# A change to a kernel

A Trainium2 kernel in Tile for eight cores. Each change is traced through the code before it is run; then its result is given, and at the end why.

## The inputs

From the reference program:

~~~python
D_MODEL = 1024
BATCH = 1
SEQ = 1024
DEPTH = 1
CHUNK = 64
EPS = 1e-6
GDN_HEADS = 4
GDN_DK = 128
GDN_DV = 128
GDN_CONV = 4
ATT_HEADS = 8
ATT_DH = 64
ATT_BAND = 9
REL_CLIP = 128
D_FF = 2816
FFN_CONV = 3
KEY_A = GDN_HEADS * GDN_DK
VAL_A = GDN_HEADS * GDN_DV
WIDTH_B = ATT_HEADS * ATT_DH
IN_SIZES = (KEY_A, KEY_A, VAL_A, VAL_A, GDN_HEADS, GDN_HEADS,
            WIDTH_B, WIDTH_B, WIDTH_B, D_MODEL, D_MODEL)
IN_SPLITS = tuple(sum(IN_SIZES[:i + 1]) for i in range(len(IN_SIZES) - 1))
D_IN = sum(IN_SIZES)
CONV_A = 2 * KEY_A + VAL_A
kernel_name = "hybrid_gdn_bandattn_convffn"
_drawn_inputs = setup_float32
def setup_float32(seed: int = 0) -> dict:
    key = jax.random.key(0)
    ks = jax.random.split(key, 20)
    f32 = jnp.float32
    nrm = lambda k, shape, s: jax.random.normal(k, shape, f32) * s
    gain = lambda k, shape: 1.0 + 0.02 * jax.random.normal(k, shape, f32)
    dt = jnp.exp(jax.random.uniform(ks[4], (DEPTH, GDN_HEADS), f32, np.log(1e-3), np.log(1e-1)))
    return {
        "x": nrm(ks[0], (BATCH, SEQ, D_MODEL), 1.0),
        "norm_mix_w": gain(ks[1], (DEPTH, D_MODEL)),
        "w_in": nrm(ks[2], (DEPTH, D_MODEL, D_IN), D_MODEL ** -0.5),
        "conv_qkv_w": nrm(ks[3], (DEPTH, GDN_CONV, CONV_A), GDN_CONV ** -0.5),
        "a_log": jnp.log(jax.random.uniform(ks[5], (DEPTH, GDN_HEADS), f32, 1.0, 16.0)),
        "dt_bias": dt + jnp.log(-jnp.expm1(-dt)),
        "gdn_norm_w": gain(ks[6], (DEPTH, GDN_DV)),
        "w_branch_a": nrm(ks[7], (DEPTH, VAL_A, D_MODEL), VAL_A ** -0.5),
        "w_branch_b": nrm(ks[8], (DEPTH, WIDTH_B, D_MODEL), WIDTH_B ** -0.5),
        "rel_bias": nrm(ks[9], (DEPTH, ATT_HEADS, 2 * REL_CLIP + 1), 0.5),
        "w_out": nrm(ks[10], (DEPTH, D_MODEL, D_MODEL), D_MODEL ** -0.5),
        "norm_ffn_w": gain(ks[11], (DEPTH, D_MODEL)),
        "w_up": nrm(ks[12], (DEPTH, D_MODEL, 2 * D_FF), D_MODEL ** -0.5),
        "conv_ffn_w": nrm(ks[13], (DEPTH, FFN_CONV, 2 * D_FF), FFN_CONV ** -0.5),
        "conv_ffn_b": nrm(ks[14], (DEPTH, 2 * D_FF), 0.02),
        "w_down": nrm(ks[15], (DEPTH, D_FF, D_MODEL), D_FF ** -0.5),
        "norm_final_w": gain(ks[16], (D_MODEL,)),
    }
def setup_float32(seed=0):
    import zlib
    import numpy as np
    out = dict(_drawn_inputs(seed))
    spreads = {}
    factors = {'norm_mix_w': 4.481,
     'gdn_norm_w': 7.719,
     'norm_ffn_w': 13.458,
     'conv_ffn_b': 13.927,
     'norm_final_w': 8.202,
     'rel_bias': 3.069}
    for name, (base, spread) in spreads.items():
        noise = np.random.default_rng([zlib.crc32(name.encode()), seed]).standard_normal(out[name].shape)
        drawn = base * np.exp(spread * noise) if base else spread * noise
        out[name] = __import__('jax').numpy.asarray(drawn.astype(out[name].dtype))
    for name, factor in factors.items():
        out[name] = (out[name] * factor).astype(out[name].dtype)
    return out
def setup_inputs():
    return {k: jnp.asarray(v).astype(jnp.bfloat16) for k, v in setup_float32(0).items()}
~~~

## The kernel

This version passes the check below.

~~~python
import numpy as np
import ml_dtypes
import concourse.bass as bass
from concourse import mybir
BF = mybir.dt.bfloat16
F32 = mybir.dt.float32
ACT = mybir.ActivationFunctionType
ALU = mybir.AluOpType
AX = mybir.AxisListType
GROUPS = [list(range(8))]
EPS = 1e-6
def input_shard_spec():
    return {}
def _constants():
    i = np.arange(128)
    a, b = i[:, None], i[None, :]
    mats = [
        a == b,
        a + b == 127,
        a <= b,
        a > b,
        np.ones((128, 128)),
        (a > b) & (a // 8 == b // 8),
        (a < b) & (a // 8 == b // 8),
    ]
    for s in (8, 16, 32, 64):
        mats.append(((b // s) % 2 == 1) & (a // s == b // s - 1))
    far = np.zeros((128, 384))
    far[0, :] = 1
    far[1, :64] = 1
    cm = np.zeros((128, 128))
    cm[1, 64:] = -30000.0
    neg = -1e30
    mats += [np.where((a > b) & (a // 8 == b // 8), 0, neg), np.where(a <= b, 0, neg), -1.0 * (a <= b)]
    mats += [far, cm]
    return np.concatenate([np.asarray(m, np.float32) for m in mats], axis=1).astype(ml_dtypes.bfloat16)
def kernel(tc, ins, outs):
    nc = tc.nc
    out = outs[0]
    pid = nc.partition_id()
    half = pid % 2
    head = pid // 2
    hoff = half * 512
    consts_np = _constants()
    cdram = nc.inline_tensor(consts_np, name="cmats")
    sel_np = np.zeros((8, 128, 2), np.float32)
    for r in range(8):
        sel_np[r, :, 0] = r % 2
        sel_np[r, :, 1] = r // 2
    seld = nc.inline_tensor(sel_np, name="coresel")
    scratch = nc.dram_tensor("relscratch", [1, 385], BF)
    from contextlib import ExitStack
    with ExitStack() as es:
        cp = es.enter_context(tc.sbuf_pool(name="cp", bufs=1))
        wp = es.enter_context(tc.sbuf_pool(name="wp", bufs=1))
        ps = es.enter_context(tc.psum_pool(name="ps", bufs=1))
        def T(pool, shape, dt, name, **kw):
            return pool.tile(shape, dt, name=name, **kw)
        def gps(shape=(128, 512), dt=F32):
            return ps.tile(list(shape), dt, name="gmm", tag="g", bufs=2)
        def fps(shape=(128, 512), dt=F32):
            return ps.tile(list(shape), dt, name="fmm", tag="f", bufs=1)
        def mps(shape=(128, 512), dt=F32):
            return ps.tile(list(shape), dt, name="pmm", tag="m", bufs=2)
        def dps(shape=(128, 512), dt=F32):
            return ps.tile(list(shape), dt, name="dmm", tag="d", bufs=2)
        def aps(shape=(128, 512), dt=F32):
            return ps.tile(list(shape), dt, name="amm", tag="a", bufs=1)
        def mm(o, l, r, start, stop):
            return nc.tensor.matmul(o, lhsT=l, rhs=r, start=start, stop=stop, skip_group_check=True)
        def after(later, earlier):
            tc.add_manual_dep(later.ins, earlier.ins.name, mybir.DependencyInfo(mybir.DependencyClass.NoSync, mybir.DependencyReason.DATA), reason="issue order")
        def a2a(dst, src, pattern, stream, rep=False):
            with tc.collective(replica_groups=GROUPS, shared_outs=[dst], sems=1, stream=stream) as cc:
                (r,) = cc.sems
                kw = dict(repeat=pattern) if rep else dict(rearrange=pattern)
                inc = cc.remote_dma_broadcast_einops(dst, src, remote_sem=r, **kw)
                cc.wait_inc(r, inc, acquire=[dst])
        nc.scalar.preload_act_table_set("exp_and_others")
        idt = T(cp, [128, 128], BF, "idt")
        ident = idt[:]
        CM = T(cp, [128, consts_np.shape[1] - 128], BF, "cmat")
        anti = CM[:, 0:128]
        mI = CM[:, 128:256]
        mS = CM[:, 256:384]
        ones = CM[:, 384:512]
        bd = CM[:, 512:640]
        bdT = CM[:, 640:768]
        levT = [CM[:, 768 + 128 * i:896 + 128 * i] for i in range(4)]
        ngA = CM[:, 1280:1408]
        ngT = CM[:, 1408:1536]
        nmI = CM[:, 1536:1664]
        far = CM[:, 1664:2048]
        cmb = T(cp, [128, 128], BF, "cmb")
        early = tc.sbuf_pool(name="early", bufs=1)
        ep = early.__enter__()
        xt = T(ep, [128, 1024], BF, "xt")
        xin = ins["x"][0]
        w_in = ins["w_in"][0].rearrange("(k p) c -> p k c", p=128)
        WGm = [T(ep, [128, 8, 128], BF, f"WG{m}") for m in range(4)]
        WAv = T(ep, [128, 8, 72], BF, "WAv")
        vecA = T(cp, [8, 128], BF, "vecA")
        vecB = T(cp, [12, 128], BF, "vecB")
        vecC = T(cp, [1, 128], BF, "vecC")
        vecF = T(cp, [64, 128], BF, "vecF")
        sel = T(cp, [128, 2], F32, "sel")
        hsc = T(cp, [128, 2], BF, "hsc")
        gate_dma = []
        def sdma(out, in_):
            d = nc.sync.dma_start(out=out, in_=in_)
            if gate_dma:
                after(d, gate_dma[0])
            return d
        def load_wg(m, base):
            return sdma(WGm[m][:], w_in[:, :, bass.ds(base + head * 128, 128)])
        sdma(xt[:], xin[bass.ds(pid * 128, 128), :])
        sdma(idt[:], cdram[:, 0:128])
        sdma(vecA[:], ins["norm_mix_w"][0].rearrange("(k p) -> k p", p=128))
        load_wg(1, 512)
        sdma(WAv[:, :, 64:72], w_in[:, :, 2048:2056])
        sdma(WAv[:, :, 0:64], w_in[:, :, bass.ds(2056 + 1024 + pid * 64, 64)])
        for m in (1, 0, 2):
            sdma(vecB[4 * m:4 + 4 * m, :], ins["conv_qkv_w"][0][:, bass.ds(m * 512 + head * 128, 128)])
        sdma(CM[:, 0:512], cdram[:, 128:640])
        sdma(CM[:, 1280:1664], cdram[:, 1408:1792])
        sdma(hsc[:, 0:1], ins["a_log"][0:1, bass.ds(head, 1)].to_broadcast([128, 1]))
        sdma(hsc[:, 1:2], ins["dt_bias"][0:1, bass.ds(head, 1)].to_broadcast([128, 1]))
        sdma(sel[:], seld[bass.ds(pid, 1), :, :].rearrange("o p c -> (o p) c"))
        sdma(vecC[:], ins["gdn_norm_w"][0:1, :])
        nexp = T(cp, [128, 1], F32, "nexp")
        nc.vector.memset(nexp[:], -0.5)
        apc = tc.sbuf_pool(name="ap", bufs=1, side="right")
        apool = apc.__enter__()
        gpc = tc.sbuf_pool(name="gp", bufs=1, side="right")
        gp = gpc.__enter__()
        warm = T(cp, [128, 512], BF, "warm")
        nc.vector.memset(warm[:], 0.0)
        Sg = T(gp, [128, 256], BF, "Sg0")
        nc.vector.memset(Sg[:, 0:128], 0.0)
        qT = T(apool, [128, 1024], BF, "qT")
        kT = T(apool, [128, 1024], BF, "kT")
        vx = T(apool, [128, 8, 128], BF, "vx")
        nc.vector.memset(qT[64:128, :], 0.0)
        nc.vector.memset(kT[64:128, :], 0.0)
        wps = fps()
        for i in range(9):
            mm(wps[:], warm[:, 0:128], warm[:], True, True)
        vcA = T(cp, [128, 8], F32, "vcA")
        vps = dps((128, 8), BF)
        nc.tensor.transpose(vps[:], vecA[:], ident[0:8, 0:8])
        nc.vector.tensor_copy(out=vcA[:], in_=vps[:])
        hTa = [T(ep, [128, 8, 4, 128], BF, f"hTa{q}") for q in range(2)]
        hs = [T(ep, [128, 4, 128], BF, f"hs{q}") for q in range(2)]
        ssq = T(cp, [128, 4], F32, "ssq")
        sqa = T(ep, [128, 512], BF, "sqa")
        sqb = T(ep, [128, 512], BF, "sqb")
        nc.scalar.activation(out=sqa[:], in_=xt[:, 0:512], func=ACT.Square, accum_out=ssq[:, 0:1])
        nc.vector.scalar_tensor_tensor(out=sqb[:], in0=xt[:, 512:1024], scalar=1.0, in1=xt[:, 512:1024], op0=ALU.mult, op1=ALU.mult, accum_out=ssq[:, 1:2])
        nc.gpsimd.tensor_tensor(out=ssq[:, 2:3], in0=ssq[:, 0:1], in1=ssq[:, 1:2], op=ALU.add)
        nc.gpsimd.tensor_scalar(out=ssq[:, 2:3], in0=ssq[:, 2:3], scalar1=1.0 / 1024, scalar2=EPS, op0=ALU.mult, op1=ALU.add)
        nc.gpsimd.tensor_tensor(out=ssq[:, 3:4], in0=ssq[:, 2:3], in1=nexp[:], op=ALU.pow)
        xs = [T(ep, [128, 512], BF, f"xs{q}") for q in range(2)]
        for q in range(2):
            nc.vector.tensor_scalar(out=xs[q][:], in0=xt[:, q * 512:(q + 1) * 512], scalar1=ssq[:, 3:4], scalar2=None, op0=ALU.mult)
            for e in range(2):
                p = (gps if q == 0 else dps)((128, 2, 128), BF)
                for k in range(2):
                    nc.tensor.transpose(p[:, k, :], xs[q][:, (2 * e + k) * 128:(2 * e + k + 1) * 128], ident)
                for k in range(2):
                    kk = 4 * q + 2 * e + k
                    if e == 0:
                        ea0 = nc.scalar.activation(out=hs[q][:, k, :], in_=p[:, k, :], func=ACT.Copy, scale=vcA[:, kk:kk + 1])
                    else:
                        nc.vector.tensor_scalar(out=hs[q][:, 2 + k, :], in0=p[:, k, :], scalar1=vcA[:, kk:kk + 1], scalar2=None, op0=ALU.mult)
            a2a(hTa[q][:].rearrange("p r k c -> p r (k c)"), hs[q][:].rearrange("p k c -> p (k c)"), "R p f -> S p R f", f"h{q}", rep=True)
        def own(k, lo=0, n=4):
            return hTa[k // 4][:, bass.ds(half * 4 + lo, n), k % 4, :]
        nc.vector.tensor_copy(out=WGm[0][0:1, 0, 0:1], in_=hs[1][0:1, 3, 0:1])
        gate_dma.append(load_wg(0, 0))
        load_wg(2, 1024)
        WA = T(ep, [128, 8, 128], BF, "WA")
        for m in range(2):
            sdma(WA[:, :, m * 64:(m + 1) * 64], w_in[:, :, bass.ds(2056 + m * 512 + pid * 64, 64)])
        sdma(CM[:, 512:1280], cdram[:, 640:1408])
        sdma(CM[:, 1664:], cdram[:, 1792:])
        rel = ins["rel_bias"][0]
        sdma(scratch[:, 0:257], rel[bass.ds(pid, 1), :])
        sdma(scratch[:, 257:385].rearrange("o (a b) -> (o a) b", b=1), rel[bass.ds(pid, 1), 256:257].to_broadcast([128, 1]))
        sdma(cmb[:], cdram[:, consts_np.shape[1] - 128:])
        load_wg(3, 1536)
        BT4 = T(cp, [128, 128], BF, "BT4")
        BT3 = T(cp, [128, 128], BF, "BT3")
        def toep(o):
            v = scratch[0:1, o:o + 128]
            return bass.AP(tensor=v.tensor, offset=v.offset, ap=[[1, 128], [1, 128]])
        sdma(BT4[:], toep(1))
        sdma(BT3[:], toep(129))
        sdma(cmb[0:1, :], scratch[0:1, 257:385])
        btm = nc.gpsimd.memset(BT4[0:64, 0:64], -30000.0)
        Wg = T(ep, [128, 8, 256], BF, "Wg")
        for m in range(2):
            sdma(Wg[:, :, m * 128:(m + 1) * 128], w_in[:, :, bass.ds(3592 + m * 1024 + pid * 128, 128)])
        xown = T(wp, [128, 1024], BF, "xown")
        for h in range(2):
            sdma(xown[h * 64:(h + 1) * 64, :], xin[bass.ds(h * 512 + pid * 64, 64), :])
        wbB = T(wp, [128, 4, 1024], BF, "wbB")
        sdma(wbB[:], ins["w_branch_b"][0].rearrange("(k p) c -> p k c", p=128))
        wbA = T(wp, [128, 4, 1024], BF, "wbA")
        sdma(wbA[:], ins["w_branch_a"][0].rearrange("(k p) c -> p k c", p=128))
        wo = T(wp, [128, 8, 1024], BF, "wo")
        sdma(wo[:], ins["w_out"][0].rearrange("(k p) c -> p k c", p=128))
        fr = pid * 352
        wu = T(wp, [128, 8, 704], BF, "wu")
        w_up = ins["w_up"][0].rearrange("(k p) c -> p k c", p=128)
        for g in range(2):
            sdma(wu[:, :, g * 352:(g + 1) * 352], w_up[:, :, bass.ds(g * 2816 + fr, 352)])
        wfin = T(wp, [128, 1024], BF, "wfin")
        sdma(wfin[:], ins["norm_final_w"][:].unsqueeze(0).to_broadcast([128, 1024]))
        nc.vector.memset(vecF[:], 0.0)
        sdma(vecF[32:40, :], ins["norm_ffn_w"][0].rearrange("(k p) -> k p", p=128))
        for g in range(2):
            for j in range(3):
                n = 128 if j < 2 else 96
                r0 = (g * 3 + j) * 4
                sdma(vecF[r0:r0 + 3, 0:n], ins["conv_ffn_w"][0][:, bass.ds(g * 2816 + fr + j * 128, n)])
                sdma(vecF[r0 + 3:r0 + 4, 0:n], ins["conv_ffn_b"][0:1, bass.ds(g * 2816 + fr + j * 128, n)])
        wpt = fps()
        for i in range(10):
            wl = mm(wpt[:], hs[1][:, 0, :], warm[:], True, True)
        nc.vector.memset(vx[:], 0.0)
        vcB = T(cp, [128, 12], F32, "vcB")
        vps = dps((128, 12), BF)
        nc.tensor.transpose(vps[:], vecB[:], ident[0:12, 0:12])
        nc.vector.tensor_copy(out=vcB[:], in_=vps[:])
        dg = [T(cp, [128, 4, 128], BF, f"dg{m}") for m in range(3)]
        for m in (1, 0, 2):
            for i in range(4):
                nc.gpsimd.tensor_scalar(out=dg[m][:, i, :], in0=ident, scalar1=vcB[:, 4 * m + i:4 * m + i + 1], scalar2=1.0, op0=ALU.mult, op1=ALU.mult)
        pk = gps()
        for k in range(8):
            m_ = mm(pk[:].rearrange("p (a b) -> p a b", a=4), WGm[1][:, k, :], own(k), k == 0, k == 7)
            if k == 3:
                for i in range(7):
                    after(mm(wpt[:].rearrange("p (a b) -> p a b", a=4), warm[:, 0:128], hTa[0][:, 0:4, 0, :], True, True), m_)
        pk3 = gps((128, 4))
        for k in range(8):
            mm(pk3[:, 0:3], WGm[1][:, k, :], hTa[k // 4][:, 3, k % 4, 125:128], k == 0, k == 7)
        ab8 = T(gp, [128, 8, 8], F32, "ab")
        for hf in range(2):
            pv = mps((128, 4, 72))
            for c in range(4):
                for k in range(8):
                    m_ = mm(pv[:, c, :], hTa[k // 4][:, hf * 4 + c, k % 4, :], WAv[:, k, :], k == 0, k == 7)
                    if hf == 1 and k == 0 and c == 0:
                        pv1 = m_
            nc.vector.tensor_copy(out=ab8[:, hf * 4:hf * 4 + 4, :], in_=pv[:, :, 64:72])
            nc.vector.tensor_copy(out=vx[:, hf * 4:hf * 4 + 4, bass.ds(half * 64, 64)], in_=pv[:, :, 0:64])
        ea = T(gp, [128, 1], F32, "ea")
        after(nc.scalar.activation(out=ea[:], in_=hsc[:, 0:1], func=ACT.Exp), ea0)
        y = T(gp, [128, 4], F32, "y")
        nc.vector.tensor_tensor(out=y[:], in0=ab8[:, bass.ds(half * 4, 4), bass.ds(head + 4, 1)].squeeze(2), in1=hsc[:, 1:2].to_broadcast([128, 4]), op=ALU.add)
        ny = T(gp, [128, 4], F32, "ny")
        nc.vector.scalar_tensor_tensor(out=ny[:], in0=y[:], scalar=-1.0, in1=y[:], op0=ALU.mult, op1=ALU.min)
        e0 = T(gp, [128, 4], F32, "e0")
        nc.scalar.activation(out=e0[:], in_=ny[:], func=ACT.Exp)
        e1 = T(gp, [128, 4], F32, "e1")
        e1i = nc.scalar.activation(out=e1[:], in_=e0[:], func=ACT.Ln, bias=1.0)
        g = T(gp, [128, 4], F32, "g")
        g0 = nc.vector.scalar_tensor_tensor(out=g[:], in0=y[:], scalar=0.0, in1=e1[:], op0=ALU.max, op1=ALU.add)
        nc.vector.tensor_scalar(out=g[:], in0=g[:], scalar1=ea[:, 0:1], scalar2=-1.0, op0=ALU.mult, op1=ALU.mult)
        eb = T(gp, [128, 4], F32, "eb")
        nc.scalar.activation(out=eb[:], in_=ab8[:, bass.ds(half * 4, 4), bass.ds(head, 1)].squeeze(2), func=ACT.Exp, scale=-1.0)
        nbeta = T(gp, [128, 4], F32, "nbeta")
        nc.vector.tensor_scalar(out=nbeta[:], in0=eb[:], scalar1=-1.0, scalar2=-1.0, op0=ALU.mult, op1=ALU.add)
        nc.vector.reciprocal(out=nbeta[:], in_=nbeta[:])
        gsb = T(gp, [128, 2, 4], BF, "gsb")
        nc.vector.tensor_copy(out=gsb[:, 0, :], in_=g[:])
        gsl = nc.vector.tensor_tensor(out=gsb[:, 1, :], in0=g[:], in1=gsb[:, 0, :], op=ALU.subtract)
        pre = [T(gp, [128, 516], BF, f"pre{m}") for m in range(3)]
        sil = [T(gp, [128, 512], BF, f"sil{m}") for m in range(3)]
        qn = T(gp, [128, 512], BF, "qn")
        kn = T(gp, [128, 512], BF, "kn")
        def proj(m, pf=gps, p=None, p3=None):
            f_ = None
            if p is None:
                p = pf()
                for k in range(8):
                    m_ = mm(p[:].rearrange("p (a b) -> p a b", a=4), WGm[m][:, k, :], own(k), k == 0, k == 7)
                    f_ = f_ or m_
                p3 = pf((128, 4))
                for k in range(8):
                    mm(p3[:, 0:3], WGm[m][:, k, :], hTa[k // 4][:, 3, k % 4, 125:128], k == 0, k == 7)
            nc.scalar.copy(out=pre[m][:, 3:515], in_=p[:])
            nc.vector.tensor_scalar(out=pre[m][:, 0:3], in0=p3[:, 0:3], scalar1=sel[:, 0:1], scalar2=None, op0=ALU.mult)
            return f_
        def conv(m, pf=gps):
            p = pf()
            for j in range(4):
                m_ = mm(p[:], dg[m][:, j, :], pre[m][:, j:j + 512], j == 0, j == 3)
                if j == 0:
                    f_ = m_
            if m == 1:
                after(pv1, m_)
            th = gp.tile([128, 512], F32, name="th", tag="th", bufs=2)
            t_ = nc.scalar.activation(out=th[:], in_=p[:], func=ACT.Tanh, scale=0.5)
            nc.vector.scalar_tensor_tensor(out=sil[m][:], in0=th[:], scalar=1.0, in1=p[:], op0=ALU.add, op1=ALU.mult)
            return t_ if m == 1 else f_
        marks = {}
        def hilo(src, name, split=2):
            t = T(gp, [128, 2, 4], BF, name)
            last = nc.vector.tensor_copy(out=t[:, 0, :], in_=src)
            if split == 2:
                last = nc.vector.tensor_tensor(out=t[:, 1, :], in0=src, in1=t[:, 0, :], op=ALU.subtract)
            marks[name] = last
            return t
        def bcast(t, rhs, split=2, pf=gps):
            pe = pf((128, 4, 128))
            for c in range(4):
                for s in range(split):
                    mm(pe[:, c, :], t[:, s, c:c + 1].to_broadcast([128, 128]), rhs, s == 0, s == split - 1)
            return pe
        def tok_rsqrt(src, eps, name, pf=gps):
            sp = pf((128, 4))
            for c in range(4):
                mm(sp[:, c:c + 1], src[:, c * 128:(c + 1) * 128], ones[:, 0:1], True, True)
            r = T(gp, [128, 4], F32, name)
            nc.vector.tensor_scalar(out=r[:], in0=sp[:], scalar1=eps, scalar2=None, op0=ALU.add)
            marks[name] = nc.gpsimd.tensor_tensor(out=r[:], in0=r[:], in1=nexp[:].to_broadcast([128, 4]), op=ALU.pow)
            return r
        def l2n(m, dst, pf=gps, split=2):
            sq = gp.tile([128, 512], BF, name="sq", tag="sq", bufs=2)
            nc.vector.tensor_tensor(out=sq[:], in0=sil[m][:], in1=sil[m][:], op=ALU.mult)
            r = tok_rsqrt(sq, 4 * EPS, f"rn{m}", pf)
            pe = bcast(hilo(r[:], f"rnb{m}", split), ident, split=split, pf=pf)
            for h in range(2):
                hs = slice(h * 256, (h + 1) * 256)
                marks[f"n{m}{h}"] = nc.vector.tensor_tensor(out=dst[:, hs], in0=sil[m][:, hs], in1=pe[:, 2 * h:2 * h + 2].rearrange("p a b -> p (a b)"), op=ALU.mult)
        def b4(m):
            return m.unsqueeze(1).to_broadcast([128, 4, 128])
        def bc4(ap):
            return ap.unsqueeze(2).to_broadcast([128, 4, 128])
        proj(1, gps, pk, pk3)
        thk = conv(1)
        after(e1i, thk)
        nbs = T(gp, [128, 2, 4], BF, "nbs")
        nc.vector.tensor_copy(out=nbs[:, 0, :], in_=nbeta[:])
        nc.vector.tensor_tensor(out=nbs[:, 1, :], in0=nbeta[:], in1=nbs[:, 0, :], op=ALU.subtract)
        l2n(1, kn, fps)
        after(btm, marks["rn1"])
        after(g0, marks["rnb1"])
        after(marks["n10"], gsl)
        apl = nc.scalar.preload_act_table_set("exp_and_others")
        after(apl, e1i)
        def decay(name, cols, rows, mask):
            pe = gps((128, 4, 128))
            mm(pe[:], ident, b4(mask), True, False)
            for s in range(2):
                mm(pe[:], cols, gsb[:, s, :].unsqueeze(2).to_broadcast([128, 4, 128]), False, False)
                for c in range(4):
                    mm(pe[:, c, :], gsb[:, s, c:c + 1].to_broadcast([128, 128]), rows, False, s == 1)
            d = T(gp, [128, 4, 128], BF, name)
            after(nc.scalar.activation(out=d[:], in_=pe[:], func=ACT.Exp), apl)
            return d
        decA = decay("decA", mI, nmI, ngA)
        decT = decay("decT", nmI, mI, ngT)
        pe = bcast(nbs, ident, pf=dps)
        kb = T(gp, [128, 512], BF, "kb")
        for h in range(2):
            hs = slice(h * 256, (h + 1) * 256)
            kbi = nc.vector.tensor_tensor(out=kb[:, hs], in0=kn[:, hs], in1=pe[:, 2 * h:2 * h + 2].rearrange("p a b -> p (a b)"), op=ALU.mult)
        N1 = [T(gp, [128, 2, 128], BF, f"N1{s}") for s in range(2)]
        N1T = [T(gp, [128, 2, 128], BF, f"N1T{s}") for s in range(2)]
        AnT = T(gp, [128, 4, 128], BF, "AnT")
        p1 = gps((128, 4, 128))
        p2 = gps((128, 4, 128))
        for c in range(4):
            cs = slice(c * 128, (c + 1) * 128)
            mm(p1[:, c, :], kb[:, cs], kn[:, cs], True, True)
            nmm = mm(p2[:, c, :], kn[:, cs], kb[:, cs], True, True)
        def b2(m):
            return m.unsqueeze(1).to_broadcast([128, 2, 128])
        def tri(s, name):
            return gp.tile([128, 2, 128], BF, name=name + str(s), tag=f"tri{s}", bufs=8)
        T1s = []
        for s in range(2):
            ss = slice(2 * s, 2 * s + 2)
            nc.vector.tensor_tensor(out=N1[s][:], in0=p1[:, ss], in1=decA[:, ss], op=ALU.mult)
            nc.vector.tensor_tensor(out=AnT[:, ss], in0=p2[:, ss], in1=decT[:, ss], op=ALU.mult)
            nc.vector.tensor_tensor(out=N1T[s][:], in0=AnT[:, ss], in1=b2(bdT), op=ALU.mult)
            T1, T1T = tri(s, "T1"), tri(s, "T1T")
            nc.vector.tensor_tensor(out=T1[:], in0=N1[s][:], in1=b2(ident), op=ALU.add)
            nc.vector.tensor_tensor(out=T1T[:], in0=N1T[s][:], in1=b2(ident), op=ALU.add)
            T1s.append([T1[:], T1T[:]])
        AM = [T(gp, [128, 4, 128], BF, f"AM{i}") for i in range(4)]
        def mul(s, name, lhsT, rhs, acc=None, dst=None, on=None):
            p = (gps if name[0] != "P" else aps if s == 0 else fps)((128, 2, 128))
            on = ("A" if s == 0 else "V") if on is None else on
            pe_acc = acc is not None and on == "A"
            for c in range(2):
                if pe_acc:
                    mm(p[:, c, :], ident, acc[:, c, :], True, False)
                marks[name + str(s)] = mm(p[:, c, :], lhsT[:, c, :], rhs[:, c, :], not pe_acc, True)
            if dst is None:
                t = tri(s, name)
                dst = t[:]
            if on == "A":
                nc.scalar.copy(out=dst, in_=p[:])
            elif acc is not None:
                nc.vector.tensor_tensor(out=dst, in0=p[:], in1=acc, op=ALU.add)
            else:
                nc.vector.tensor_copy(out=dst, in_=p[:])
            return dst
        st = []
        n2 = []
        for s in range(2):
            n2.append((mul(s, "N2", N1T[s][:], N1[s][:], on="A"), mul(s, "N2T", N1[s][:], N1T[s][:], on="V" if s else "A")))
            st.append(T1s[s])
        for i in range(4):
            nc.gpsimd.tensor_tensor(out=AM[i][:], in0=AnT[:], in1=b4(levT[i]), op=ALU.mult)
        n4 = []
        for s in range(2):
            n4.append(mul(s, "N4T", n2[s][0], n2[s][1]))
            a, b = st[s]
            st[s] = [mul(s, "T2", n2[s][1], a, acc=a), mul(s, "T2T", a, n2[s][1], acc=b, on="V")]
        for s in range(2):
            a, b = st[s]
            st[s] = [mul(s, "T4", n4[s], a, acc=a), mul(s, "T4T", a, n4[s], acc=b, on="A" if s else "V")]
        TnT = T(gp, [128, 4, 128], BF, "Tfin")
        for li in range(4):
            pm = []
            for s in range(2):
                pm.append(mul(s, f"P{li}", AM[li][:, 2 * s:2 * s + 2], st[s][0]))
            for s in range(2):
                a, b = st[s]
                na = mul(s, f"Ta{li}", b, pm[s], acc=a) if li < 3 else None
                nb_ = mul(s, f"TaT{li}", pm[s], b, acc=b, on="A" if s else "V", dst=None if li < 3 else TnT[:, 2 * s:2 * s + 2])
                st[s] = [na, nb_]
        after(proj(0, dps), nmm)
        proj(2, dps)
        after(conv(0, dps), marks["N2T1"])
        after(conv(2, dps), marks["T2T1"])
        dcp = dps((128, 3, 4))
        for idx, w in enumerate((mI, mS, ones)):
            for s in range(2):
                mm(dcp[:, idx, :], w, gsb[:, s, :], s == 0, s == 1)
        dcol = T(gp, [128, 3, 4], F32, "dcol")
        nc.scalar.activation(out=dcol[:], in_=dcp[:], func=ACT.Exp)
        bcol = T(gp, [128, 2, 4], F32, "bcol")
        nc.vector.scalar_tensor_tensor(out=bcol[:, 0, :], in0=nbeta[:], scalar=-1.0, in1=dcol[:, 0, :], op0=ALU.mult, op1=ALU.mult)
        nc.vector.tensor_scalar(out=bcol[:, 1, :], in0=nbeta[:], scalar1=-0.5, scalar2=None, op0=ALU.mult)
        pe = bcast(gsb, mI, pf=dps)
        gamB = T(gp, [128, 512], BF, "gamB")
        nc.scalar.activation(out=gamB[:], in_=pe[:].rearrange("p a b -> p (a b)"), func=ACT.Exp)
        kt = dps((128, 4, 128), BF)
        for c in range(4):
            nc.tensor.transpose(kt[:, c, :], kn[:, c * 128:(c + 1) * 128], ident)
        kbg = T(gp, [128, 4, 128], BF, "kbg")
        kd = T(gp, [128, 4, 128], BF, "kd")
        vb = T(gp, [128, 4, 128], BF, "vb")
        nc.vector.tensor_tensor(out=kbg[:], in0=kt[:], in1=bc4(bcol[:, 0, :]), op=ALU.mult)
        nc.vector.tensor_tensor(out=kd[:], in0=kt[:], in1=bc4(dcol[:, 1, :]), op=ALU.mult)
        vt = dps((128, 4, 128), BF)
        for c in range(4):
            nc.tensor.transpose(vt[:, c, :], sil[2][:, c * 128:(c + 1) * 128], ident)
        nc.vector.tensor_tensor(out=vb[:], in0=vt[:], in1=bc4(bcol[:, 1, :]), op=ALU.mult)
        l2n(0, qn, dps, split=1)
        PT = T(gp, [128, 4, 128], BF, "PT")
        p = dps((128, 4, 128))
        for c in range(4):
            mm(p[:, c, :], kn[:, c * 128:(c + 1) * 128], qn[:, c * 128:(c + 1) * 128], True, True)
        nc.vector.tensor_tensor(out=PT[:], in0=p[:], in1=decT[:], op=ALU.mult)
        qg = T(gp, [128, 512], BF, "qg")
        nc.vector.tensor_tensor(out=qg[:], in0=qn[:], in1=gamB[:], op=ALU.mult)
        for hf in range(2):
            p = mps()
            for k in range(8):
                m_ = mm(p[:].rearrange("p (a b) -> p a b", a=4), WA[:, k, 0:128], hTa[k // 4][:, hf * 4:hf * 4 + 4, k % 4, :], k == 0, k == 7)
                if k == 0 and hf == 1:
                    after(m_, marks["T4T1"])
            nc.scalar.mul(out=qT[0:64, hf * 512:(hf + 1) * 512], in_=p[0:64, :], mul=0.125)
            nc.scalar.copy(out=kT[0:64, hf * 512:(hf + 1) * 512], in_=p[64:128, :])
        wTn = T(gp, [128, 4, 128], BF, "wTn")
        p = gps((128, 4, 128))
        for c in range(4):
            mm(p[:, c, :], kbg[:, c, :], TnT[:, c, :], True, True)
        nc.scalar.mul(out=wTn[:], in_=p[:], mul=-1.0)
        nc.gpsimd.tensor_copy(out=Sg[:, 128:256], in_=ident)
        Ss = [Sg]
        us = []
        for c in range(4):
            p = gps((128, 256))
            mm(p[:, 0:128], TnT[:, c, :], vb[:, c, :], True, False)
            mm(p[:, 0:128], wTn[:, c, :], Ss[c][:, 0:128], False, True)
            mm(p[:, 128:256], wTn[:, c, :], Ss[c][:, 128:256], True, True)
            u = T(gp, [128, 256], BF, f"u{c}")
            nc.scalar.copy(out=u[:], in_=p[:])
            us.append(u)
            d = gps((128, 256))
            mm(d[:], kd[:, c, :], u[:], True, True)
            Sn = T(gp, [128, 256], BF, f"Sg{c+1}")
            nc.vector.scalar_tensor_tensor(out=Sn[:], in0=Ss[c][:], scalar=dcol[:, 2, c:c + 1], in1=d[:], op0=ALU.mult, op1=ALU.add)
            Ss.append(Sn)
        vcC = T(cp, [128, 1], F32, "vcC")
        vps = fps((128, 1), BF)
        nc.tensor.transpose(vps[:], vecC[:], ident[0:1, 0:1])
        nc.vector.tensor_copy(out=vcC[:], in_=vps[:])
        p = fps()
        for k in range(8):
            mm(p[:].rearrange("p (a b) -> p a b", a=4), WGm[3][:, k, :], own(k), k == 0, k == 7)
        zs = T(gp, [128, 512], BF, "zs")
        th = gp.tile([128, 512], F32, name="th", tag="th", bufs=2)
        nc.scalar.activation(out=th[:], in_=p[:], func=ACT.Tanh, scale=0.5)
        nc.vector.scalar_tensor_tensor(out=zs[:], in0=th[:], scalar=1.0, in1=p[:], op0=ALU.add, op1=ALU.mult)
        nc.vector.tensor_scalar(out=zs[:], in0=zs[:], scalar1=vcC[:], scalar2=0.5 * float(np.sqrt(128.0)), op0=ALU.mult, op1=ALU.mult)
        Sall = T(gp, [128, 8, 128], BF, "Sall")
        a2a(Sall[:], Ss[4][:, 0:128], "R p f -> S p R f", "state", rep=True)
        oH = T(gp, [128, 512], BF, "oH")
        ph = gps()
        for c in range(4):
            cs = slice(c * 128, (c + 1) * 128)
            mm(ph[:, cs], Ss[c][:, 128:256], qg[:, cs], True, False)
            mm(ph[:, cs], us[c][:, 128:256], PT[:, c, :], False, True)
        nc.scalar.copy(out=oH[:], in_=ph[:])
        Sin = T(gp, [128, 128], BF, "Sin")
        sini = nc.vector.tensor_scalar(out=Sin[:], in0=Sall[:, bass.ds(head * 2, 1), :].squeeze(1), scalar1=sel[:, 0:1], scalar2=None, op0=ALU.mult)
        oT = gps()
        for c in range(4):
            cs = slice(c * 128, (c + 1) * 128)
            mm(oT[:, cs], Ss[c][:, 0:128], qg[:, cs], True, False)
            mm(oT[:, cs], us[c][:, 0:128], PT[:, c, :], False, False)
            oTl = mm(oT[:, cs], Sin[:], oH[:, cs], False, True)
        sqo = T(gp, [128, 512], BF, "sqo")
        sqi = nc.scalar.activation(out=sqo[:], in_=oT[:], func=ACT.Square)
        oz = T(gp, [128, 512], F32, "oz")
        ozi = nc.vector.tensor_tensor(out=oz[:], in0=oT[:], in1=zs[:], op=ALU.mult)
        ro = tok_rsqrt(sqo, 16384 * EPS, "ro")
        pe = bcast(hilo(ro[:], "rob", 1), ident, split=1)
        oa = T(gp, [128, 512], BF, "oa")
        oai = nc.vector.tensor_tensor(out=oa[:], in0=oz[:], in1=pe[:].rearrange("p a b -> p (a b)"), op=ALU.mult)
        oar = T(apool, [128, 8, 64], BF, "oar")
        a2a(oar[:], oa[:].rearrange("p (s c) -> p s c", s=8), "R p S f -> S p R f", "oa")
        gts = [T(apool, [128, 8, 2, 64], BF, f"gts{i}") for i in range(2)]
        grx = [T(apool, [128, 8, 2, 64], BF, f"grx{i}") for i in range(2)]
        def gate(gi, hf):
            p = fps()
            for k in range(8):
                m_ = mm(p[:].rearrange("p (a b) -> p a b", a=4), Wg[:, k, gi * 128:(gi + 1) * 128], hTa[k // 4][:, hf * 4:hf * 4 + 4, k % 4, :], k == 0, k == 7)
                if k == 0:
                    f_ = m_
                    if gi > 0:
                        after(m_, oTl)
            nc.scalar.activation(out=gts[gi][:, :, hf, :], in_=p[:].rearrange("p (s c) -> p s c", s=8), func=ACT.Tanh, scale=0.5)
            return f_
        obT = T(apool, [128, 1024], BF, "obT")
        obr = []
        obh = T(apool, [128, 2, 4, 64], BF, "obh")
        def obsum(h):
            o2 = obr[h][:].rearrange("p (j two) c -> p j two c", two=2)
            return nc.vector.tensor_tensor(out=obh[:, h], in0=o2[:, :, 0, :], in1=o2[:, :, 1, :], op=ALU.add)
        nms = []
        tps = []
        nmd = []
        TS = 4
        for t in range(8):
            nb = min(t, 4) + 1
            b0 = 5 - nb
            qs = qT[:, t * 128:(t + 1) * 128]
            nm = apool.tile([128, 3], F32, name="nm", tag="nm", bufs=3)
            rs = apool.tile([128, 3], F32, name="rs", tag="rs", bufs=3)
            Pb = apool.tile([128, 640], BF, name="Pb", tag="Pb", bufs=2)
            dd = dps((128, 2, 128))
            po = dd[:, 1, :]
            parts = [(slice(512, 640), None)]
            if nb > 1:
                S = mps()
                kx = t - 4 + b0
                mm(S[:, b0 * 128:512], qs, kT[:, kx * 128:t * 128], True, False)
                if b0 < 3:
                    mm(S[:, b0 * 128:384], cmb[:], far[:, b0 * 128:384], False, False)
                mm(S[:, 384:512], BT3[:], anti, False, True)
                parts.append((slice(b0 * 128, 512), S))
            Sd = dd[:, 0, :]
            m_ = mm(Sd, qs, kT[:, t * 128:(t + 1) * 128], True, False)
            if t == TS:
                after(m_, oTl)
            mm(Sd, BT4[:], anti, False, True)
            srcs = [Sd] + ([S[:, b0 * 128:512]] if nb > 1 else [])
            nmd.append(len(nms))
            for i, (sl, _) in enumerate(parts):
                nms.append(nc.vector.tensor_reduce(out=nm[:, i:i + 1], in_=srcs[i], axis=AX.X, op=ALU.max, negate=True))
            if nb > 1:
                v_ = nc.vector.tensor_tensor(out=nm[:, 2:3], in0=nm[:, 0:1], in1=nm[:, 1:2], op=ALU.min)
                if t == TS:
                    after(marks["rob"], v_)
                nmin = v_
            if t == TS:
                after(nms[-1], sini)
                after(nms[-2], sini)
            mx = nm[:, 2:3] if nb > 1 else nm[:, 0:1]
            for i, (sl, _) in enumerate(parts):
                e_ = nc.scalar.activation(out=Pb[:, sl], in_=srcs[i], func=ACT.Exp, bias=mx, accum_out=rs[:, i:i + 1])
                if t == TS:
                    after(e_, sqi)
            rr = apool.tile([128, 1], F32, name="rr", tag="rr", bufs=3)
            if nb > 1:
                nc.vector.tensor_tensor(out=rs[:, 2:3], in0=rs[:, 0:1], in1=rs[:, 1:2], op=ALU.add)
            nc.vector.reciprocal(out=rr[:], in_=rs[:, 2:3] if nb > 1 else rs[:, 0:1])
            Pn = apool.tile([128, 640], BF, name="Pn", tag="Pn", bufs=2)
            v_ = nc.vector.tensor_scalar(out=Pn[:, b0 * 128:640], in0=Pb[:, b0 * 128:640], scalar1=rr[:], scalar2=None, op0=ALU.mult)
            if t == TS - 1:
                after(v_, sini)
            tp = aps((128, 640), BF)
            for b in range(b0, 5):
                m_ = nc.tensor.transpose(tp[:, b * 128:(b + 1) * 128], Pn[:, b * 128:(b + 1) * 128], ident)
                if b == b0:
                    tps.append(m_)
            PTs = apool.tile([128, 640], BF, name="PTs", tag="PTs", bufs=2)
            nc.vector.tensor_copy(out=PTs[:, b0 * 128:640], in_=tp[:, b0 * 128:640])
            for b in range(b0, 5):
                polast = mm(po, vx[:, t - 4 + b, :], PTs[:, b * 128:(b + 1) * 128], b == b0, b == 4)
            nc.scalar.copy(out=obT[:, t * 128:(t + 1) * 128], in_=po)
            if t % 4 == 3:
                ov_ = T(apool, [128, 8, 64], BF, f"obr{t // 4}")
                a2a(ov_[:], obT[:, t // 4 * 512:t // 4 * 512 + 512].rearrange("p (s c) -> p s c", s=8), "R p S c -> S p R c", f"ob{t // 4}")
                obr.append(ov_)
        vc = T(cp, [128, 64], F32, "vc")
        vps = gps((128, 64), BF)
        nc.tensor.transpose(vps[:], vecF[:], ident[0:64, 0:64])
        nc.vector.tensor_copy(out=vc[:], in_=vps[:])
        t1s = []
        oa4 = oar[:].rearrange("p (j two) c -> p j (two c)", two=2)
        for gi in range(2):
            for hf in range(2):
                g11 = gate(gi, hf)
            a2a(grx[gi][:].rearrange("p r h c -> p r (h c)"), gts[gi][:].rearrange("p s h c -> p s (h c)"), "R p S f -> S p R f", f"gates{gi}")
        for q in range(2):
            pa = gps((128, 4, 128))
            for ct in range(4):
                col = (q * 4 + ct) * 128
                for j in range(4):
                    lastpa = mm(pa[:, ct, :], wbA[:, j, col:col + 128], oa4[:, j, :], j == 0, j == 3)
            if q == 0:
                after(tps[6], lastpa)
            ga = grx[0][:, q * 4:q * 4 + 4].rearrange("p r h c -> p r (h c)")
            t1 = T(apool, [128, 4, 128], F32, f"t1{q}")
            nc.vector.scalar_tensor_tensor(out=t1[:], in0=ga, scalar=1.0, in1=pa[:], op0=ALU.add, op1=ALU.mult)
            t1s.append(t1)
        o0 = obsum(0)
        after(nms[nmd[6]], o0)
        pbs = []
        for q in range(2):
            pb = mps((128, 4, 128))
            pbs.append(pb)
            for ct in range(4):
                col = (q * 4 + ct) * 128
                for j in range(4):
                    lastpa = mm(pb[:, ct, 0:64], wbB[:, j, col:col + 128], obh[:, 0, j, :], j == 0, j == 3)
        early.__exit__(None, None, None)
        wdp = es.enter_context(tc.sbuf_pool(name="wdp", bufs=1, reuse_waits="tile"))
        wd = [T(wdp, [128, 8, 1024], BF, f"wd{j}") for j in range(3)]
        gpc.__exit__(None, None, None)
        mp = es.enter_context(tc.sbuf_pool(name="mp", bufs=1, reuse_waits="tile"))
        obsum(1)
        mixT = [T(mp, [128, 4, 128], BF, f"mixT{q}") for q in range(2)]
        for q in range(2):
            for ct in range(4):
                col = (q * 4 + ct) * 128
                for j in range(4):
                    mm(pbs[q][:, ct, 64:128], wbB[:, j, col:col + 128], obh[:, 1, j, :], j == 0, j == 3)
            gb = grx[1][:, q * 4:q * 4 + 4].rearrange("p r h c -> p r (h c)")
            t2 = mp.tile([128, 4, 128], F32, name="t2", tag="t2", bufs=2)
            nc.vector.scalar_tensor_tensor(out=t2[:], in0=gb, scalar=1.0, in1=pbs[q][:], op0=ALU.add, op1=ALU.mult)
            nc.vector.tensor_tensor(out=mixT[q][:], in0=t1s[q][:], in1=t2[:], op=ALU.add)
        x1 = T(mp, [128, 1024], F32, "x1")
        ss2 = T(mp, [128, 8], F32, "ss2")
        junk = T(mp, [128, 1024], BF, "junk")
        px = [dps(), dps()]
        for q in range(2):
            for n in range(2):
                for k in range(4):
                    mm(px[n][:], mixT[q][:, k, :], wo[:, q * 4 + k, n * 512:(n + 1) * 512], q == 0 and k == 0, q == 1 and k == 3)
        for n in range(2):
            sl = slice(n * 512, (n + 1) * 512)
            nc.vector.scalar_tensor_tensor(out=x1[:, sl], in0=px[n][:], scalar=0.5, in1=xown[:, sl], op0=ALU.mult, op1=ALU.add)
            nc.scalar.activation(out=junk[:, sl], in_=x1[:, sl], func=ACT.Square, accum_out=ss2[:, n:n + 1])
        def rstd2(o, a, b):
            nc.gpsimd.tensor_tensor(out=o, in0=a, in1=b, op=ALU.add)
            nc.gpsimd.tensor_scalar(out=o, in0=o, scalar1=1.0 / 1024, scalar2=EPS, op0=ALU.mult, op1=ALU.add)
            nc.gpsimd.tensor_tensor(out=o, in0=o, in1=nexp[:], op=ALU.pow)
        rstd2(ss2[:, 2:3], ss2[:, 0:1], ss2[:, 1:2])
        h2 = [T(mp, [128, 512], BF, f"h2{n}") for n in range(2)]
        hp = aps((128, 8, 128), BF)
        for n in range(2):
            sl = slice(n * 512, (n + 1) * 512)
            nc.vector.tensor_scalar(out=h2[n][:], in0=x1[:, sl], scalar1=ss2[:, 2:3], scalar2=None, op0=ALU.mult)
            for k in range(4):
                nc.tensor.transpose(hp[:, n * 4 + k, :], h2[n][:, k * 128:(k + 1) * 128], ident)
        h2t = [T(mp, [128, 8, 64], BF, f"h2t{h}") for h in range(2)]
        apc.__exit__(None, None, None)
        late = es.enter_context(tc.sbuf_pool(name="late", bufs=1, side="right", reuse_waits="tile"))
        h2a = [late.tile([128, 8, 8, 64], BF, name=f"h2a{h}", tag=f"big{h}", bufs=1) for h in range(2)]
        for h in range(2):
            nc.vector.tensor_tensor(out=h2t[h][:], in0=hp[:, :, h * 64:(h + 1) * 64], in1=vc[:, 32:40].unsqueeze(2).to_broadcast([128, 8, 64]), op=ALU.mult)
            a2a(h2a[h][:].rearrange("p r k c -> p r (k c)"), h2t[h][:].rearrange("p k c -> p (k c)"), "R p f -> S p R f", f"h2{h}", rep=True)
        wpt = fps()
        for i in range(8):
            mm(wpt[:], warm[:, 0:128], h2t[0][:].rearrange("p k c -> p (k c)"), True, True)
        w_down = ins["w_down"][0].rearrange("(r q) c -> q r c", q=352)
        for j in range(3):
            n = 128 if j < 2 else 96
            for rr in range(0, 8, 4):
                nc.gpsimd.tensor_copy(out=wd[j][0:1, rr:rr + 1, 0:1], in_=h2a[1][0:1, 0:1, 0, 0:1])
                nc.sync.dma_start(out=wd[j][0:n, rr:rr + 4], in_=w_down[j * 128:j * 128 + n, rr:rr + 4])
        ub = [[T(late, [128, 1026], BF, f"ub{g}{j}") for j in range(3)] for g in range(2)]
        for g in range(2):
            for j in range(3):
                nc.gpsimd.memset(ub[g][j][:, 0:2], 0.0)
        act = [T(late, [128, 1024], BF, f"act{j}") for j in range(3)]
        arx = [T(late, [128, 8, 2, 64], BF, f"arx{j}") for j in range(3)]
        def up_tile(h, j):
            n = 128 if j < 2 else 96
            cv = []
            o = h * 512
            for g in range(2):
                u = ub[g][j]
                base = (g * 3 + j) * 4
                p = (gps if g == 0 else dps)()
                for k in range(8):
                    mm(p[0:n, :], wu[:, k, g * 352 + j * 128:g * 352 + j * 128 + n], h2a[h][:, :, k, :], k == 0, k == 7)
                nc.scalar.copy(out=u[0:n, 2 + o:2 + o + 512], in_=p[0:n, :])
                a = late.tile([128, 512], BF, name="cva", tag=f"cva{g}", bufs=2)
                b = late.tile([128, 512], BF, name="cvb", tag="cvb", bufs=2)
                c = late.tile([128, 512], BF, name="cvc", tag="cvc", bufs=2)
                nc.vector.tensor_scalar(out=a[0:n], in0=u[0:n, 2 + o:514 + o], scalar1=vc[0:n, base + 2:base + 3], scalar2=vc[0:n, base + 3:base + 4], op0=ALU.mult, op1=ALU.add)
                nc.vector.tensor_scalar(out=b[0:n], in0=u[0:n, 1 + o:513 + o], scalar1=vc[0:n, base + 1:base + 2], scalar2=None, op0=ALU.mult)
                nc.vector.tensor_scalar(out=c[0:n], in0=u[0:n, o:512 + o], scalar1=vc[0:n, base:base + 1], scalar2=None, op0=ALU.mult)
                nc.vector.tensor_tensor(out=a[0:n], in0=a[0:n], in1=b[0:n], op=ALU.add)
                nc.vector.tensor_tensor(out=a[0:n], in0=a[0:n], in1=c[0:n], op=ALU.add)
                cv.append(a)
            th = late.tile([128, 512], BF, name="tg", tag="tg", bufs=2)
            nc.scalar.activation(out=th[0:n], in_=cv[0][0:n], func=ACT.Tanh, scale=0.5)
            sg = late.tile([128, 512], BF, name="sgt", tag="sgt", bufs=2)
            nc.vector.scalar_tensor_tensor(out=sg[0:n], in0=th[0:n], scalar=1.0, in1=cv[0][0:n], op0=ALU.add, op1=ALU.mult)
            nc.vector.scalar_tensor_tensor(out=act[j][0:n, o:o + 512], in0=sg[0:n], scalar=0.5, in1=cv[1][0:n], op0=ALU.mult, op1=ALU.mult)
        PD = [mps(), mps()]
        def down_tile(j):
            n = 128 if j < 2 else 96
            for nn in range(2):
                for r in range(8):
                    mm(PD[nn][:], arx[j][0:n, r].rearrange("p h c -> p (h c)"), wd[j][0:n, r, nn * 512:(nn + 1) * 512], j == 0 and r == 0, j == 2 and r == 7)
        for j in range(3):
            up_tile(0, j)
        for j in range(3):
            n = 128 if j < 2 else 96
            up_tile(1, j)
            a2a(arx[j][0:n], act[j][0:n, :].rearrange("p (h s c) -> p h s c", h=2, s=8), "R p h S c -> S p R h c", f"act{j}")
        for j in range(3):
            down_tile(j)
        x3 = T(late, [128, 1024], F32, "x3")
        ss3 = T(late, [128, 8], F32, "ss3")
        for n in range(2):
            sl = slice(n * 512, (n + 1) * 512)
            nc.vector.tensor_tensor(out=x3[:, sl], in0=PD[n][:], in1=x1[:, sl], op=ALU.add)
            nc.scalar.activation(out=junk[:, sl], in_=x3[:, sl], func=ACT.Square, accum_out=ss3[:, n:n + 1])
        rstd2(ss3[:, 2:3], ss3[:, 0:1], ss3[:, 1:2])
        xo = [T(late, [128, 512], BF, f"xo{n}") for n in range(2)]
        xall = [late.tile([128, 8, 512], BF, name=f"xall{n}", tag=f"big{n}", bufs=1) for n in range(2)]
        ov = out[0].rearrange("(h r c) d -> h c r d", h=2, r=8)
        for n in range(2):
            sl = slice(n * 512, (n + 1) * 512)
            nc.vector.scalar_tensor_tensor(out=xo[n][:], in0=x3[:, sl], scalar=ss3[:, 2:3], in1=wfin[:, sl], op0=ALU.mult, op1=ALU.mult)
            a2a(xall[n][:], xo[n][:], "R p f -> S p R f", f"fin{n}", rep=True)
            for h in range(2):
                nc.sync.dma_start(out=ov[h, :, :, sl], in_=xall[n][h * 64:(h + 1) * 64])
~~~

## The check

Each version is built for the chip and then run in the instruction-level simulator with its race detector on. The run must end, and the outputs must be finite and agree with the reference within bounds. A version can fail by a data race, a semaphore race, a deadlock, NaN or inf, wrong values, a read of memory that it has not written, or a refusal by the build. The simulator fills memory that was never written with NaN and refuses most reads of bytes that still belong to an earlier tile. Tile gives a tile its slot at its first write; tiles of one tag take their slots in the order in which the code first writes them, while other ready work may be reordered; a deadlock over slots is found when the kernel is built. The race detector takes semaphore waits and drains, with what follows from them, as order. Queue order serves between TensorE's matmuls and transposes, except in the row-tile case below; on another engine it does not order a compute instruction's write after an earlier compute instruction's read, whatever the distance. It also counts as data races, when nothing orders them, two engines on one PSUM bank and 32-partition quadrant, reads included; two matmuls from different row tiles of one tiling mode into one bank and quadrant; and two Pool instructions in which different Q7 cores both read or both write the same 16 partitions, the cores being counted from each operand's start partition. A wait on an engine's compute instruction covers its earlier compute instructions. Most reads of SBUF or PSUM bytes last written under another tensor's name are refused, padding included.

## Change 1, to the kernel above

~~~diff
--- before.py
+++ after.py
@@ -2,6 +2,8 @@
 import ml_dtypes
 import concourse.bass as bass
 from concourse import mybir
+from concourse.libnrt import PhysicalAddress
+from concourse.replica_groups import get_dma_mask_from_physical, logical_to_physical_core_id
 BF = mybir.dt.bfloat16
 F32 = mybir.dt.float32
 ACT = mybir.ActivationFunctionType
@@ -754,6 +756,9 @@
             n = 128 if j < 2 else 96
             up_tile(1, j)
             a2a(arx[j][0:n], act[j][0:n, :].rearrange("p (h s c) -> p h s c", h=2, s=8), "R p h S c -> S p R h c", f"act{j}")
+        xall = [late.tile([128, 8, 512], BF, name=f"xall{n}", tag=f"big{n}", bufs=1) for n in range(2)]
+        for n in range(2):
+            nc.gpsimd.memset(xall[n][:], 0.0)
         for j in range(3):
             down_tile(j)
         x3 = T(late, [128, 1024], F32, "x3")
@@ -764,11 +769,23 @@
             nc.scalar.activation(out=junk[:, sl], in_=x3[:, sl], func=ACT.Square, accum_out=ss3[:, n:n + 1])
         rstd2(ss3[:, 2:3], ss3[:, 0:1], ss3[:, 1:2])
         xo = [T(late, [128, 512], BF, f"xo{n}") for n in range(2)]
-        xall = [late.tile([128, 8, 512], BF, name=f"xall{n}", tag=f"big{n}", bufs=1) for n in range(2)]
         ov = out[0].rearrange("(h r c) d -> h c r d", h=2, r=8)
         for n in range(2):
             sl = slice(n * 512, (n + 1) * 512)
             nc.vector.scalar_tensor_tensor(out=xo[n][:], in0=x3[:, sl], scalar=ss3[:, 2:3], in1=wfin[:, sl], op0=ALU.mult, op1=ALU.mult)
-            a2a(xall[n][:], xo[n][:], "R p f -> S p R f", f"fin{n}", rep=True)
+        with tc.collective(replica_groups=GROUPS, shared_outs=[xall[0][:], xall[1][:]], sems=2, stream="fin") as cc:
+            for arm in tc.SwitchCoreId([mybir.EngineType.Pool]):
+                r = arm.logical % 8
+                chip = arm.logical - r
+                phys = [logical_to_physical_core_id(chip + i, arm.node_id_4, trn_type="TRN2") for i in range(8)]
+                masks = [get_dma_mask_from_physical(q_, phys[0]) for q_ in phys]
+                dst = PhysicalAddress.from_phys(phys[0], node_id=arm.node_id_4)
+                for n in range(2):
+                    cc.remote_dma(xall[n][:, r, :], xo[n][:], remote_sem=cc.sems[n], pid=dst.pnc, routing_id=dst.rid, dma_engine_mask=masks[r])
+                if r == 0:
+                    for n in range(2):
+                        cc.wait_inc(cc.sems[n], sum(bin(m_).count("1") for m_ in masks), acquire=[xall[n][:]])
+        for n in range(2):
+            sl = slice(n * 512, (n + 1) * 512)
             for h in range(2):
                 nc.sync.dma_start(out=ov[h, :, :, sl], in_=xall[n][h * 64:(h + 1) * 64])
~~~

### Trace

1. Hunks in order.
 - Imports: `PhysicalAddress`, `get_dma_mask_from_physical` and `logical_to_physical_core_id`.
 - Before `down_tile`: the two `xall` tiles (tags `big0` and `big1`, `bufs=1`, bf16 [128, 8, 512]) are created here, and each is zeroed by `nc.gpsimd.memset(xall[n][:], 0.0)`.
 - Tail: the old creation of `xall` is removed. The two `a2a(xall[n][:], xo[n][:], "R p f -> S p R f", ...)` broadcasts, each with its own wait, are removed.
 - Tail: one collective on stream `"fin"` with two semaphores is added. A switch over core ids on Pool sends `xo[n]` to `xall[n][:, r, :]` of `phys[0]`, and only the arm with `r == 0` waits.
 - The output DMAs move to a separate loop after the collective.

2. Slots. `h2a[h]` holds 8·8·64 = 4096 bf16 elements, 8192 bytes per partition. `xall[n]` holds 8·512 = 4096 elements, also 8192 bytes, so the tag does not grow.
 The first write of `xall[0]` is now the Pool memset. Readers of `h2a` are the matmuls of `up_tile(0, j)` and `up_tile(1, j)`, plus the one-element `tensor_copy` from `h2a[1]` into `wd`. All stand earlier in the code than the memset, so the release has its accessors behind it.
 Can Pool block on this while holding something that the release needs? The last `h2a` readers are the matmuls of `up_tile(1, 2)`. They need `wu`, PSUM tags `g` and `d`, and `h2a`. The copies that free those PSUM slots are on ScalarE. Nothing there waits for a later Pool instruction, so no cycle forms.

3. Legality of the memset. It writes SBUF from Pool, bf16, 128 partitions. Each Q7 core owns 16 partitions, and both memsets start at partition 0, so each partition group is touched by its own core in both. The next Pool work on these bytes is the collective. No PSUM operand appears.

4. Memset against incoming data on core 0. Could core 5's block land at `xall[0][:, 5, :]` before core 0's memset has run, and then be zeroed? The collective lists `shared_outs=[xall[0][:], xall[1][:]]`, and its ready signals are what the peers wait for. The memset precedes the collective in the trace and touches the same tile, so a signal that stands for that buffer follows the memset. The old version depended on the same signal to keep arriving bytes off `h2a`. The body of `tc.collective` is left out, but the shared-output list covers exactly the written bytes.

5. Loop over arms, by hand.
 - Core 0: `r = 0`, `chip = 0`, `phys` has 8 entries, and `masks[0]` goes from `phys[0]` to itself. Two sends fill `xall[0][:, 0, :]` and `xall[1][:, 0, :]`, then come two waits.
 - Core 3: `r = 3`. It sends [128, 512] from `xo[0]` and `xo[1]` into slot 3 of core 0, with no wait.
 - Core 7: slot 7, likewise.
 Shapes agree: `xall[n][:, r, :]` is [128, 512], as is `xo[n][:]`. Slots 0 to 7 on core 0 are all written.

6. Semaphore totals. Eight senders each increment `cc.sems[n]` on core 0, and the wait asks for the sum of the popcounts of eight masks. The Trainium skill, on DMA completion, says that participating engines finish independently and only the full count means that the data landed. The threshold here is the full sum over all senders, so no subset can meet it if one increment comes per masked engine. The body of `remote_dma` is left out, so that unit cannot be confirmed from the page. Each `n` has its own semaphore, so increments for `n=1` cannot satisfy the wait for `n=0`. Cores 1 to 7 neither receive increments nor wait.

7. The reader of `xo`. Sends read `xo[n]`, written by VectorE, which in turn reads `ss3[:, 2:3]` from Pool. `xo` has no reuse afterwards, so removing the broadcast's wait on the seven senders exposes no later write to its bytes.

8. Output DMAs on core 0. `nc.sync.dma_start(out=ov[h, :, :, sl], in_=xall[n][h * 64:(h + 1) * 64])` follows `cc.wait_inc(..., acquire=[xall[n][:]])`. With `h=0`, `n=0`, partitions 0 to 63 go to rows `r*64 + c` for `r` 0 to 7, columns 0 to 511. With `h=1`, `n=1`, rows 512 to 1023 and columns 512 to 1023 are filled. That matches `xown`, whose half `h` loads rows `h * 512 + pid * 64`. Core 0's output is complete and correct.

9. Output DMAs on cores 1 to 7. Who writes `xall` there before the read? The removed `a2a` used pattern `"R p f -> S p R f"` with `repeat`, so every core received all eight blocks. Now every send has destination `PhysicalAddress.from_phys(phys[0], ...)`. On core 3 the only local writer of `xall[0]` is the memset. Not even its own block stays local, since slot 3 goes to core 0.
 The output DMA stands outside the switch and outside `if r == 0`, so core 3 runs it and writes 1024 × 1024 zeros to `out`. The read is of written memory and the values are finite, so neither NaN nor an unwritten read arises.

10. Does this matter to the comparison? `out = outs[0]` is addressed at full shape without any `pid`, and the passing version fills it completely on each core. If `out` is each core's own tensor, seven of eight copies are now zero. If it were one shared tensor, zero writes would collide with core 0's data. Which copies the comparison reads is a line left out. No printed line limits it to core 0: `input_shard_spec` returns `{}` and there is no output specification. The requirement is that the outputs agree with the reference, and zeros do not.

11. Weighing. Slots, shapes, reuse and the threshold close on the printed lines, subject to the unseen collective bodies. The change in result that is certain on every schedule is step 9: seven cores emit zeros. A pass is possible if only core 0's tensor is compared; the riskiest access is then the remote write over the memset bytes, which `shared_outs` closes. From the printed lines, the likelier failure is expected to be wrong values on cores 1 to 7.

Verdict before the run: it gives wrong values (chance of passing: 45 in 100).

### Result

The version passed the check.

## Why change 1 passed

A near version read memory that it had not written, or went out of bounds:

~~~text
concourse.bass_interp.WorkerFailure: Worker process crashed during simulation: 2 (exit code 1), 3 (exit code 1), 4 (exit code 1), 5 (exit code 1), 6 (exit code 1), 7 (exit code 1), 8 (exit code 1)
Worker 2 raised RuntimeError: Attempt to read data for sbuf tensor xall0_1872 (id: 298) accessed memory that's potentially conflicting with
- h2a0_1497 (line 703, id: 232)
(The other workers' errors are in this exception's `raised`, and on stderr.)
~~~

From that version to this one:

~~~diff
--- before.py
+++ after.py
@@ -757,4 +757,7 @@
             up_tile(1, j)
             a2a(arx[j][0:n], act[j][0:n, :].rearrange("p (h s c) -> p h s c", h=2, s=8), "R p h S c -> S p R h c", f"act{j}")
+        xall = [late.tile([128, 8, 512], BF, name=f"xall{n}", tag=f"big{n}", bufs=1) for n in range(2)]
+        for n in range(2):
+            nc.gpsimd.memset(xall[n][:], 0.0)
         for j in range(3):
             down_tile(j)
@@ -767,5 +770,4 @@
         rstd2(ss3[:, 2:3], ss3[:, 0:1], ss3[:, 1:2])
         xo = [T(late, [128, 512], BF, f"xo{n}") for n in range(2)]
-        xall = [late.tile([128, 8, 512], BF, name=f"xall{n}", tag=f"big{n}", bufs=1) for n in range(2)]
         ov = out[0].rearrange("(h r c) d -> h c r d", h=2, r=8)
         for n in range(2):
~~~

The weakest place is the output loop on cores 1 to 7. `cc.remote_dma(xall[n][:, r, :], ...)` sends every block to `phys[0]`, so nothing arrives there, yet `nc.sync.dma_start(out=ov[h, :, :, sl], in_=xall[n][h * 64:(h + 1) * 64])` runs on every core.

`xall` takes over the `big0` and `big1` slots of `h2a`. The added `nc.gpsimd.memset(xall[n][:], 0.0)` writes all 4096 elements per partition under `xall`'s name. The near version lacks it. There workers 2 to 8 fail; the one error printed, worker 2's, is a read of `xall0`, whose bytes still belong to `h2a0`. Worker 1 is not listed. This fits core 0, where eight sends fill slots 0 to 7. The deciding rule, from the check and the message, is that most reads of SBUF or PSUM bytes last written under another tensor's name are refused, the read of `xall0` here among them.

The waits hold too. `cc.wait_inc` only announces a count; the join pads the arms that announce less, so the later reads on cores 1 to 7 do not hang.

Those seven cores store zeros. As the run passed, the comparison likely reads core 0's output alone; no printed line states this. A run on the chip: not run.

The trace in hindsight. Step 10 and the weighing went wrong. Step 9 rightly found that the memset is the only writer of `xall` on seven cores and that they store zeros. Step 10 then argued "No printed line limits it to core 0" and leaned to a mismatch, treating silence as evidence that every copy is compared. The printed code gave a sign the other way: `phys[0]` as the only destination and `if r == 0` around the wait assemble the result on core 0 on purpose, and the memset serves only to make the other cores' reads legal. That suggests a check of core 0's output, though it does not prove it.

Step 6 is false where it says cores 1 to 7 do not wait: `cc.wait_inc` executes nothing in an arm, and reads after the join wait for the largest announced count, with the other arms padded up to it. Steps 1 and 5 share that error about the waiting arm. The slot, shape and name checks in steps 2, 5 and 9 hold.

To carry over. When a broadcast becomes a gather to one core but every core still reads the receive buffer, check what writes those bytes under that buffer's name on the other cores. Separately establish whose output is compared before calling their finite values wrong.
